# A change to a kernel

A Trainium2 kernel in raw Bass. Each change is traced through the code before it is run; then its result is given, and at the end why.

## The inputs

From the reference program:

~~~python
D_MODEL = 1024
BATCH = 1
SEQ = 512
DEPTH = 1
D_MIX = D_MODEL
N_GROUPS = 4
GROUP = D_MIX // N_GROUPS
HEAD_DIM = 64
LRU_BLOCKS = GROUP // HEAD_DIM
LRU_BLOCK_DIM = GROUP // LRU_BLOCKS
LRU_CONV = 4
LRU_C = 8.0
SC_CONV = 3
FOX_HEADS = GROUP // HEAD_DIM
NSA_HEADS = GROUP // HEAD_DIM
CMP_LEN = 32
CMP_STRIDE = 16
CMP_HIDDEN = 128
SLC_BLOCK = 64
SLC_TOPK = 16
WINDOW = 512
Q_BLOCK = 128
REL_BUCKETS = 32
REL_MAX_DIST = 128
D_FF = ((8 * D_MODEL // 3 + 255) // 256) * 256
NEG_INF = -1e30
BIG = 1e30
RMS_EPS = 1e-6
C_LRU_X = 0
C_LRU_G = C_LRU_X + GROUP
C_SC_B = C_LRU_G + GROUP
C_SC_C = C_SC_B + GROUP
C_SC_X = C_SC_C + GROUP
C_FOX_Q = C_SC_X + GROUP
C_FOX_K = C_FOX_Q + GROUP
C_FOX_V = C_FOX_K + GROUP
C_FOX_F = C_FOX_V + GROUP
C_NSA_Q = C_FOX_F + FOX_HEADS
C_NSA_KV = C_NSA_Q + GROUP
C_NSA_G = C_NSA_KV + 6 * HEAD_DIM
N_IN = C_NSA_G + 3 * NSA_HEADS
DEPTH_2 = 2
GRID_W = 64
CTX_LEN = 256
N_AB_LAYERS = (DEPTH_2 + 1) // 2
N_C_LAYERS = DEPTH_2 // 2
def setup_inputs(seed=0):
    out = dict(first_inputs(seed))
    for name, value in second_inputs(seed + 1).items():
        if name != "x":
            out[name + "_2"] = value
    return out
def setup_inputs(seed=0):
    import zlib
    import numpy as np
    out = dict(_drawn_inputs(seed))
    spreads = {}
    factors = {'lru_b_gates': 5.811,
     'fox_qk_norm': 3.736,
     'nsa_qk_norm': 3.867,
     'nsa_gate_bias': 8.0,
     'norm_ffn': 3.215,
     'norm1_g_2': 3.195,
     'rw_w2_2': 5.145,
     'rw_ln_w_2': 24.126,
     'rw_ln_b_2': 55.111,
     'mla_g_qa_2': 8.0,
     'mla_w_q_up_2': 2.976,
     'mla_g_kva_2': 6.112,
     'mla_g_q_2': 8.0,
     'mla_g_k_2': 8.0,
     'gqa_g_q_2': 8.0,
     'gqa_g_k_2': 8.0,
     'norm2_g_2': 3.938,
     'rw_k_k_2': 4.29,
     'router_b_2': 4.476}
    for name, (base, spread) in spreads.items():
        noise = np.random.default_rng([zlib.crc32(name.encode()), seed]).standard_normal(out[name].shape)
        drawn = base * np.exp(spread * noise) if base else spread * noise
        out[name] = jnp.asarray(drawn.astype(out[name].dtype))
    for name, factor in factors.items():
        out[name] = (out[name] * factor).astype(out[name].dtype)
    return out
~~~

## The kernel

This version passes the check below. Parts that the changes do not touch are left out, as marked.

~~~python
from contextlib import ExitStack, nullcontext
import numpy as np
import concourse.bass as bass
from concourse import mybir
P = 128
F32 = mybir.dt.float32
F32R = mybir.dt.float32r
U32 = mybir.dt.uint32
I32 = mybir.dt.int32
ALU = mybir.AluOpType
ACT = mybir.ActivationFunctionType
AX_X = mybir.AxisListType.X
# ... lines 13 to 16 left out
ALLTOK = CTX + SEQ
# ... lines 18 to 25 left out
CMP_LEN, CMP_STRIDE, CMP_HID = 32, 16, 128
# ... lines 27 to 88 left out
        self.order, self.at = [], 0
# ... lines 90 to 108 left out
class Norm(Stage):
    REST_BY_POOL = 5
    def __init__(self, k, src, dst, tiles, group, segs, gain, ones, shift=None, parts=None):
        super().__init__(k)
        self.src, self.dst, self.tiles, self.group = src, dst, tiles, group
        self.gain, self.ones, self.shift, self.parts = gain, ones, shift, parts
        self.first, self.end = segs[0][0], segs[-1][1]
        self.W = W = 256 if len(segs) == 2 else P
        self.blocks = [(a, a + W) for a in range(self.first, self.end, W)]
# ... lines 118 to 121 left out
        self.sums, self.roots = self.count("norm_sums", 1), self.count("norm_roots", 1)
# ... lines 123 to 143 left out
    def tensor(self, pe):
# ... lines 145 to 151 left out
        pe.drain().then_inc(self.sums[0], 1)
        pe.wait_ge(self.inverses[0], self.inverses[1] + 1)
        for j in range(len(self.blocks)):
            rows = slice(32 * j, 32 * j + 32)
            t_.matmul(self.kern.ps[4 + j][:, 0:self.width], ident[rows, 32 * j:32 * j + 1].broadcast_to([32, P]),
                      self.root(32 * j, 32 * j + 32), start=True, stop=True)
        pe.drain().then_inc(self.spread[0], 1)
    def scalar(self, act):
        s_, toks = self.nc.scalar, slice(self.first, self.end)
        for t in range(self.tiles):
            if t not in self.by_vector:
                s_.activation(self.dst[:, t, toks], self.src[:, t, toks], ACT.Square).then_inc(self.squares[0][0], 1)
        if self.ahead is not None:
            self.ahead.first_rounded(act)
        act.wait_ge(self.sums[0], self.sums[1] + 1)
        n = 32 * len(self.blocks)
        s_.activation(self.root(0, n), self.kern.ps[0][0:n, 0:self.width], ACT.Sqrt,
                      bias=self.kern.eps[0:n, 0:1]).then_inc(self.roots[0], 1)
        for t in range(self.tiles):
            if self.shift is not None:
                act.wait_ge(self.scaled[0], self.scaled[1] + t + 1)
                for a, b, _, _ in self.runs:
                    last = s_.activation(self.dst[:, t, a:b], self.dst[:, t, a:b], ACT.Identity, bias=self.shift(t, a))
# ... lines 175 to 177 left out
            if self.parts is not None:
                s_.activation(self.parts[0][:, t, :], self.dst[:, t, toks], ACT.Copy).then_inc(self.rounded[0], 1)
    def rest(self, eng, me, t):
        me.wait_ge(self.rounded[0], self.rounded[1] + t + 1)
        return eng.tensor_tensor(out=self.parts[1][:, t, :], in0=self.dst[:, t, self.first:self.end],
                                 in1=self.parts[0][:, t, :].bitcast(F32), op=ALU.subtract)
    def vector(self, dve):
        v, W, toks = self.nc.vector, self.W, slice(self.first, self.end)
# ... lines 186 to 208 left out
class Split(Stage):
    def __init__(self, k, src, hi, lo, tiles=KT, behind=None, divided=False):
        super().__init__(k)
        self.src, self.hi, self.lo, self.tiles = src, hi, lo, tiles
# ... lines 213 to 219 left out
    def scalar(self, act):
# ... lines 221 to 224 left out
        for t in range(self.tiles):
            if self.divided:
                self.behind.wait_divided(act, t)
            self.nc.scalar.activation(self.hi[:, t, :], self.src[:, t, :], ACT.Copy).then_inc(self.rounded[0], 1)
# ... lines 229 to 235 left out
class Project(Stage):
    def __init__(self, k, src, segs, tiles, out, at, gate=None, heads=False, source=None):
# ... lines 238 to 241 left out
        self.src, self.segs, self.tiles, self.out, self.gate, self.heads = src, segs, tiles, out, gate, heads
# ... lines 243 to 293 left out
    def round_tile(self, act, t):
# ... lines 295 to 298 left out
        self.nc.scalar.activation(self.w_hi[:, t % 2], self.tile_weights(self.kern.slots, t),
                                  ACT.Copy).then_inc(self.rounded[0], 1)
# ... lines 301 to 310 left out
    def scalar(self, act):
        ns = len(self.segs)
        for t in range(self.tiles + 2):
            if t < self.tiles and (t >= 2 or self.source is None):
                self.round_tile(act, t)
            for n in range((t - 2) * ns, (t - 1) * ns):
# ... lines 317 to 319 left out
                for x, dst in self.pieces(n):
                    last = self.nc.scalar.activation(dst, x, ACT.Copy)
# ... lines 322 to 339 left out
class TokenProject(Stage):
# ... lines 341 to 376 left out
    def scalar(self, act):
        for t in range(KT):
            self.source.wait_tile(act, t)
            self.nc.scalar.activation(self.parts[0][:, t, :], self.split_src[:, t, :], ACT.Copy).then_inc(self.rounded[0], 1)
# ... lines 381 to 390 left out
class Experts(Stage):
# ... lines 392 to 468 left out
    def scalar(self, act):
        nc, kern, ns = self.nc, self.kern, self.ns
        def body(i, chunks):
            def rounding(*items):
                for j in items:
                    item = self.first + j
                    kern.slot_ready(act, item, turn=i)
                    act.wait_ge(self.tally.sem("weights_used"), i * 6 + (item - 2))
                    nc.scalar.activation(kern.w_hi[:, item % 3, :], kern.slot(item), ACT.Copy).then_inc(self.rounded[0], 1)
            rounding(0, 1, 2)
            for v in range(chunks * ns):
# ... lines 480 to 493 left out
                for ft in (0, 1):
                    act.wait_ge(self.raw[0], u * 2 + (self.raw[1] + ft + 1))
                    nc.scalar.activation(kern.hidden[0][:, v % 2, ft, 0:b - a], kern.sigm[:, ft, 0:b - a],
                                         ACT.Copy).then_inc(self.hid_hi[0], 1)
        self.turns(act, body)
    def vector(self, dve):
        nc, kern, ns = self.nc, self.kern, self.ns
        def weights_rest(i, j, half):
            item, cols = self.first + j, slice(half * (SLOT_COLS // 2), (half + 1) * (SLOT_COLS // 2))
# ... lines 503 to 505 left out
            if half:
# ... lines 507 to 575 left out
class HeadNorm(Stage):
# ... lines 577 to 606 left out
    def scalar(self, act):
        nc, kern = self.nc, self.kern
        nc.scalar.activation(self.ident_r, kern.ident, ACT.Copy).then_inc(self.hot[0], 1)
# ... lines 610 to 618 left out
        for g, w in enumerate(self.widths):
            act.wait_ge(self.inv[0], self.inv[1] + g + 1)
            nc.scalar.activation(self.parts[:, g, 0, 0:w], self.root_of(g), ACT.Copy).then_inc(self.hi[0], 1)
# ... lines 622 to 738 left out
class Attention(Stage):
    def __init__(self, k, d, keys, kv_heads, per_kv, q_tiles, q, key, value, out, bias=None, factor=None, add=False, ada=None, ada_at=0):
        super().__init__(k)
        self.ada, self.ada_at = ada, ada_at
        self.d, self.keys, self.hk, self.g, self.nt = d, keys, kv_heads, per_kv, q_tiles
        self.q, self.key, self.value, self.out, self.bias, self.factor, self.add = q, key, value, out, bias, factor, add
        self.biased, self.probs, self.probs_t = k.biased, k.probs, k.probs_t
# ... lines 746 to 749 left out
        (self.staged, self.scores, self.maxed, self.exped, self.turned, self.copied, self.pv,
         self.outed) = (self.count(x, n) for x in names)
        self.kts = [(i, min(P, keys - i * P)) for i in range(-(-keys // P))]
# ... lines 753 to 755 left out
    def s_psum(self, par):
        return self.kern.psum[:, 2 * par:2 * par + 2, :].rearrange("p a b -> p (a b)")[:, 0:self.keys]
    def tensor(self, pe):
        nc, kern = self.nc, self.kern
        pt = kern.psum[:, 4:6, :].rearrange("p a b -> p (a b)")
        def scores(hk, u, par):
            pe.wait_ge(self.staged[0], u + (self.staged[1] + 1))
            s = self.s_psum(par)
            for a in range(0, self.keys, 512):
                b = min(a + 512, self.keys)
                last = nc.tensor.matmul(s[:, a:b], kern.q_stage[0:self.d, par, :], self.key(hk, a, b),
                                        start=True, stop=True)
            last.then_inc(self.scores[0], 1)
        def turn(hk, ahead):
            for v, (h, t, u, par) in enumerate(self.units(hk)):
                pe.wait_ge(self.exped[0], u + (self.exped[1] + 1))
                pe.wait_ge(self.copied[0], u + self.copied[1])
                for i, n in self.kts:
                    last = nc.tensor.transpose(pt[0:n, i * P:i * P + P], self.probs[:, par, i * P:i * P + n],
                                               kern.ident)
                last.then_inc(self.turned[0], 1)
                if ahead or v + 2 < self.per:
                    scores(hk + (v + 2) // self.per, u + 2, par)
                if self.ada is not None:
                    self.ada.products(pe, self.ada_at + u)
                    if self.ada_at + u:
                        self.ada.turn(pe, self.ada_at + u - 1)
                    if self.ada_at + u == self.ada.n - 1:
                        self.ada.turn(pe, self.ada_at + u)
                pe.wait_ge(self.copied[0], u + (self.copied[1] + 1))
                pe.wait_ge(self.outed[0], u + (self.outed[1] - 1))
                for i, n in self.kts:
                    last = nc.tensor.matmul(kern.ps[6 + par][:, 0:HD], self.probs_t[0:n, par, i * P:(i + 1) * P],
                                            self.value(i, n, hk), start=(i == 0), stop=(i == len(self.kts) - 1))
                last.then_inc(self.pv[0], 1)
        scores(0, 0, 0)
        scores(0, 1, 1)
        if self.ada is not None:
            for hk in range(self.hk):
                turn(hk, hk < self.hk - 1)
            return
        with pe.Fori(0, self.hk - 1) as hk:
            turn(hk, True)
        turn(self.hk - 1, False)
    def gpsimd(self, pool):
        with pool.Fori(0, self.hk) as hk:
            for h, t, u, par in self.units(hk):
                pool.wait_ge(self.scores[0], u + (self.scores[1] - 1))
                self.nc.gpsimd.tensor_copy(self.kern.q_stage[0:self.d, par, :], self.q(h, t)).then_inc(self.staged[0], 1)
    def scalar(self, act):
        nc, kern = self.nc, self.kern
        pt = kern.psum[:, 4:6, :].rearrange("p a b -> p (a b)")
        def exponentials(u, par):
            act.wait_ge(self.maxed[0], u + (self.maxed[1] + 1))
            act.wait_ge(self.outed[0], u + (self.outed[1] - 1))
            src = self.s_psum(par) if self.bias is None else self.biased[:, par, 0:self.keys]
            nc.scalar.activation(self.probs[:, par, 0:self.keys], src, ACT.Exp, bias=kern.neg_max[:, par:par + 1],
                                 accum_out=kern.row_sum[:, par:par + 1]).then_inc(self.exped[0], 1)
        def copy(u, par):
            act.wait_ge(self.turned[0], u + (self.turned[1] + 1))
            act.wait_ge(self.pv[0], u + (self.pv[1] - 1))
            n = self.kts[0][1]
            w = len(self.kts) * P
            nc.scalar.activation(self.probs_t[0:n, par, 0:w], pt[0:n, 0:w], ACT.Copy).then_inc(self.copied[0], 1)
        def turn(hk, ahead):
            for v, (h, t, u, par) in enumerate(self.units(hk)):
                copy(u, par)
                if ahead or v + 1 < self.per:
                    exponentials(u + 1, 1 - par)
                if self.ada is not None:
                    self.ada.copy(act, self.ada_at + u)
        exponentials(0, 0)
        if self.ada is not None:
            for hk in range(self.hk):
                turn(hk, hk < self.hk - 1)
            return
        with act.Fori(0, self.hk - 1) as hk:
            turn(hk, True)
        turn(self.hk - 1, False)
    def vector(self, dve):
        nc, kern = self.nc, self.kern
        def maximum(h, t, u, par):
            dve.wait_ge(self.scores[0], u + (self.scores[1] + 1))
            src = self.s_psum(par)
            if self.bias is not None:
                nc.vector.tensor_tensor(out=self.biased[:, par, 0:self.keys], in0=src, in1=self.bias(h, t), op=ALU.add)
                dve.drain()
                src = self.biased[:, par, 0:self.keys]
            nc.vector.reduce_max(kern.row_max[:, par:par + 1], src, AX_X)
            dve.drain()
            nc.vector.tensor_scalar(kern.neg_max[:, par:par + 1], kern.row_max[:, par:par + 1], -1.0, None,
                                    ALU.mult).then_inc(self.maxed[0], 1)
        def output(h, t, u, par):
            dve.wait_ge(self.pv[0], u + (self.pv[1] + 1))
            r, o = kern.row_inv[:, par:par + 1], kern.ps[6 + par][:, 0:HD]
            nc.vector.reciprocal(r, kern.row_sum[:, par:par + 1])
            dve.drain()
            if self.factor is not None:
                nc.vector.tensor_tensor(out=r, in0=r, in1=self.factor(h, t), op=ALU.mult)
                dve.drain()
            dst = self.out(h, t)
            if self.add:
                ins = nc.vector.scalar_tensor_tensor(out=dst, in0=o, scalar=r, in1=dst, op0=ALU.mult, op1=ALU.add)
            else:
                ins = nc.vector.tensor_scalar(dst, o, r, None, ALU.mult)
            ins.then_inc(self.outed[0], 1)
        def turn(hk, ahead):
            units = list(self.units(hk)) + (list(self.units(hk + 1))[0:2] if ahead else [])
            for v in range(self.per):
                if v + 2 < len(units):
                    maximum(*units[v + 2])
                if self.ada is not None and self.ada_at + units[v][2]:
                    self.ada.move(dve, self.ada_at + units[v][2] - 1)
                output(*units[v])
        first = list(self.units(0))
        maximum(*first[0])
        maximum(*first[1])
        if self.ada is not None:
            for hk in range(self.hk):
                turn(hk, hk < self.hk - 1)
            if self.ada_at + self.hk * self.per == self.ada.n:
                self.ada.move(dve, self.ada.n - 1)
            return
        with dve.Fori(0, self.hk - 1) as hk:
            turn(hk, True)
        turn(self.hk - 1, False)
class PairAttention(Stage):
    def __init__(self, k, units, copies, needs, out, groups, probs_at, at):
        super().__init__(k)
        self.units, self.copies, self.needs, self.out, self.groups = units, copies, needs, out, groups
        n = len(units)
        names = (("q_staged", len(copies)), ("scores_summed", n), ("max_ready", n), ("exp_done", n), ("probs_turned", n),
                 ("probs_copied", n), ("pv_summed", n // 2), ("head_out", n // 2))
        (self.staged, self.scores, self.maxed, self.exped, self.turned, self.copied, self.pv,
         self.outed) = (self.count(x, c) for x, c in names)
        self.inverted, self.inv_turned = self.count("norm_inverses", 1), self.count("blocks_turned", 1)
        self.inv_moved, self.spread = self.count("blocks_moved", 1), self.count("head_spread", len(groups))
        keys = max(u[1] for u in units)
        self.divided = self.count("heads_divided", len(groups))
        self.probs = k.part(probs_at, 2, keys)
        self.probs_t = k.part(at, 4, keys)
        self.sums = k.part(at + 4 * keys, n)
        self.rows = k.part(at + 4 * keys + n, P)
    def wait_values(self, eng):
        eng.wait_ge(self.pv[0], self.pv[1] + len(self.units) // 2)
    def wait_divided(self, eng, g):
        eng.wait_ge(self.divided[0], self.divided[1] + g + 1)
    def key_tiles(self, u):
        return range(self.units[u][1] // P)
    def score_bank(self, u):
        groups, keys, _ = self.units[u]
        banks = self.kern.psum[:, 2 * (u % 2):2 * (u % 2) + 2, :]
        if len(groups) == 2:
            return banks[:, :, 0:keys // 2]
        return banks.rearrange("p a b -> p (a b)")[:, 0:keys].rearrange("p (a b) -> p a b", a=1)
    def turned_bank(self, u):
        return self.kern.psum[:, 4 + 2 * (u % 2):6 + 2 * (u % 2), :].rearrange("p a b -> p (a b)")
    def out_bank(self):
        return self.kern.ps[7][:, 256:256 + P]
    def tensor(self, pe):
# ... lines 916 to 921 stand in the diff
                for a in range(0, n, 512):
                    b = min(a + 512, n)
                    last = t_.matmul(s[:, r, a:b], q, key[:, a:b], start=True, stop=True)
            last.then_inc(self.scores[0], 1)
        def turn(u):
            pe.wait_ge(self.exped[0], self.exped[1] + u + 1)
            if u >= 2:
                pe.wait_ge(self.copied[0], self.copied[1] + u - 1)
            if u % 2 and u >= 3:
                pe.wait_ge(self.outed[0], self.outed[1] + u // 2)
            for i in self.key_tiles(u):
                last = t_.transpose(self.turned_bank(u)[:, i * P:(i + 1) * P], self.probs[:, u % 2, i * P:(i + 1) * P], kern.ident)
            last.then_inc(self.turned[0], 1)
        def values(p):
            pe.wait_ge(self.copied[0], self.copied[1] + 2 * p + 2)
            tiles = self.key_tiles(2 * p)
            for i in tiles:
                for e in (0, 1):
                    u = 2 * p + e
                    last = t_.matmul(self.out_bank()[64 * e:64 * e + 64, :], self.units[u][2](i),
                                     self.probs_t[:, u % 4, i * P:(i + 1) * P], start=(i == 0), stop=(i == len(tiles) - 1))
# ... lines 943 to 954 stand in the diff
        pe.wait_ge(self.inv_moved[0], self.inv_moved[1] + 1)
        pe.wait_ge(self.outed[0], self.outed[1] + U // 2)
        for g, (pairs, _) in enumerate(self.groups):
            for i, p in enumerate(pairs):
                for e in (0, 1):
                    hot = kern.ident[0:U, 2 * p + e:2 * p + e + 1].broadcast_to([U, 64])
                    last = t_.matmul(kern.ps[g % 8][64 * e:64 * e + 64, i * P:(i + 1) * P], hot, self.rows[0:U, :], start=True,
                                     stop=True)
            last.then_inc(self.spread[0], 1)
    def gpsimd(self, pool):
        for dst, src in self.copies:
            self.nc.gpsimd.tensor_copy(dst, src).then_inc(self.staged[0], 1)
    def scalar(self, act):
        s_, U = self.nc.scalar, len(self.units)
        def exponentials(u):
            act.wait_ge(self.maxed[0], self.maxed[1] + u + 1)
            if u >= 2:
                act.wait_ge(self.turned[0], self.turned[1] + u - 1)
            groups, keys, _ = self.units[u]
            s_.activation(self.probs[:, u % 2, 0:keys].rearrange("p (r c) -> p r c", r=len(groups)), self.score_bank(u), ACT.Exp,
                          bias=self.kern.neg_max[:, u % 2:u % 2 + 1], accum_out=self.sums[:, u:u + 1]).then_inc(self.exped[0], 1)
        def copy(u):
            act.wait_ge(self.turned[0], self.turned[1] + u + 1)
            if u >= 4:
                act.wait_ge(self.pv[0], self.pv[1] + (u - 4) // 2 + 1)
            keys = self.units[u][1]
            s_.activation(self.probs_t[:, u % 4, 0:keys], self.turned_bank(u)[:, 0:keys], ACT.Copy).then_inc(self.copied[0], 1)
        exponentials(0)
        for u in range(U):
            if u + 1 < U:
                exponentials(u + 1)
            copy(u)
        act.wait_ge(self.inv_turned[0], self.inv_turned[1] + 1)
        s_.activation(self.rows[0:U, :], self.kern.ps[0][0:U, 0:P], ACT.Copy).then_inc(self.inv_moved[0], 1)
    def vector(self, dve):
        v, kern, U = self.nc.vector, self.kern, len(self.units)
        def maximum(u):
            dve.wait_ge(self.scores[0], self.scores[1] + u + 1)
            par = slice(u % 2, u % 2 + 1)
            v.reduce_max(kern.row_max[:, par], self.score_bank(u), mybir.AxisListType.XY)
            dve.drain()
            v.tensor_scalar(kern.neg_max[:, par], kern.row_max[:, par], -1.0, None, ALU.mult).then_inc(self.maxed[0], 1)
        def output(p):
            dve.wait_ge(self.pv[0], self.pv[1] + p + 1)
# ... lines 999 to 1009 stand in the diff
        for g, (pairs, dst) in enumerate(self.groups):
            dve.wait_ge(self.spread[0], self.spread[1] + g + 1)
            v.tensor_tensor(out=dst, in0=dst, in1=kern.ps[g % 8][:, 0:P * len(pairs)],
                            op=ALU.mult).then_inc(self.divided[0], 1)
class Turn(Stage):
    def __init__(self, k, groups):
        super().__init__(k)
        self.groups = groups
        self.turned = self.count("blocks_turned", len(groups))
        self.moved = self.count("blocks_moved", len(groups))
    def tensor(self, pe):
        for n, (blocks, _) in enumerate(self.groups):
            if n >= 4:
                pe.wait_ge(self.moved[0], self.moved[1] + n - 3)
            for i, x in enumerate(blocks):
                last = self.nc.tensor.transpose(self.kern.ps[n % 4][:, i * P:(i + 1) * P], x, self.kern.ident)
            last.then_inc(self.turned[0], 1)
    def scalar(self, act):
        for n, (blocks, dst) in enumerate(self.groups):
            act.wait_ge(self.turned[0], self.turned[1] + n + 1)
            self.nc.scalar.activation(dst, self.kern.ps[n % 4][:, 0:P * len(blocks)],
                                      ACT.Copy).then_inc(self.moved[0], 1)
class FromHbm(Stage):
    def __init__(self, k, pairs):
        super().__init__(k)
        self.beside(pairs)
class ConvMixers(Stage):
    def __init__(self, k, z, y, work):
        super().__init__(k)
        self.z, self.y = z, y
        self.xc, self.r, self.i, self.b, self.t, self.g = (work[:, n * 1024:(n + 1) * 1024].rearrange(
            "p (c t) -> p c t", c=2) for n in range(6))
        self.v = self.count("mixer_vector", 5)
        self.a = self.count("mixer_scalar", 5)
        self.p = self.count("mixer_gates", 1)
    def conv(self, dve, out, x, taps, w, lo):
        for sh in range(lo, taps):
            self.nc.vector.scalar_tensor_tensor(out=out[:, sh:SEQ], in0=x[:, 0:SEQ - sh], scalar=w(taps - 1 - sh),
                                                in1=out[:, sh:SEQ], op0=ALU.mult, op1=ALU.add)
            dve.drain()
    def vector(self, dve):
        v, C, z, sm = self.nc.vector, self.kern.const, self.z, self.kern.small
        for c in (0, 1):
            v.tensor_scalar(self.xc[:, c, :], z[:, c, :], C("lru_cw", c * 4 + 3), C("lru_cb", c), ALU.mult, ALU.add)
            dve.drain()
            self.conv(dve, self.xc[:, c, :], z[:, c, :], 4, lambda i, c=c: C("lru_cw", c * 4 + i), 1)
        lam = C("lru_lam", 0, 2)
        v.tensor_scalar(sm[:, 0:2], lam, -1.0, None, ALU.mult)
        dve.drain()
        v.tensor_tensor(out=sm[:, 2:4], in0=sm[:, 0:2], in1=lam, op=ALU.max)
        v.tensor_scalar(sm[:, 4:6], sm[:, 0:2], 0.0, None, ALU.max)
        dve.drain().then_inc(self.v[0], 1)
        for c in (0, 1):
            u = self.t[:, c, :]
            v.tensor_tensor(out=u, in0=z[:, 6 + c, :], in1=z[:, 8 + c, :], op=ALU.mult)
            dve.drain()
            s = self.g[:, c, :]
            v.tensor_scalar(s, u, C("sc_w", c * 3 + 2), None, ALU.mult)
            dve.drain()
            self.conv(dve, s, u, 3, lambda i, c=c: C("sc_w", c * 3 + i), 1)
            v.tensor_tensor(out=self.y[:, 2 + c, :], in0=s, in1=z[:, 4 + c, :], op=ALU.mult)
            dve.drain()
# ... lines 1072 to 1124 left out
class FoxRows(Stage):
    def __init__(self, k, toks, rows):
        super().__init__(k)
        self.toks, self.rows = toks, rows
# ... lines 1129 to 1134 left out
    def scalar(self, act):
        act.wait_ge(self.turned[0], self.turned[1] + 1)
        self.nc.scalar.activation(self.rows, self.kern.ps[0][0:4, :], ACT.Copy)
# ... lines 1138 to 1240 left out
class AdaBeside:
    def __init__(self, k, c_pad, mods, biases, units):
# ... lines 1243 to 1249 left out
        self.copied = self.count("ada_copied", units)
# ... lines 1251 to 1254 left out
    def rows(self, i):
# ... lines 1256 to 1258 left out
    def products(self, pe, i):
        w = self.kern.slot_ready(pe, self.first + i).rearrange("p (k c) -> p k c", k=KT)
        if i >= 2:
            pe.wait_ge(self.copied[0], self.copied[1] + i - 1)
        for half in (0, 1):
            for j in range(4):
                kt = 4 * half + j
                last = self.nc.tensor.matmul(self.bank(i)[32 * j:32 * j + 32, 0:256], self.c_pad[:, kt, :], w[:, kt, :],
                                             start=(half == 0), stop=(half == 1))
        last.then_inc(self.summed[0], 1)
        pe.drain().then_inc(self.tally.sem("weights_used"), 1)
    def turn(self, pe, i):
        pe.wait_ge(self.copied[0], self.copied[1] + i + 1)
        if i >= 1:
            pe.wait_ge(self.moved[0], self.moved[1] + i)
        for half in (0, 1):
            last = self.nc.tensor.matmul(self.kern.psum[:, 5, 2 * half:2 * half + 2],
                                         self.rows(i)[:, half * P:(half + 1) * P], self.kern.const("ada_sel", 0, 2),
                                         start=True, stop=True)
        last.then_inc(self.turned[0], 1)
    def copy(self, act, i):
# ... lines 1280 to 1282 left out
        self.nc.scalar.activation(self.rows(i), self.bank(i)[:, 0:256], ACT.Copy).then_inc(self.copied[0], 1)
# ... lines 1284 to 1311 left out
class LocalProject(Stage):
# ... lines 1313 to 1328 left out
    def move(self, eng, which):
        for n in range(which, len(self.groups), 2):
# ... lines 1331 to 1334 left out
            else:
                ins = self.nc.scalar.activation(dst, self.bank(n), ACT.Copy)
# ... lines 1337 to 1344 left out
        self.p, self.tiles, self.mu, self.tmp, self.tanh, self.sigm = p, tiles, mu, tmp, tanh, sigm
# ... lines 1346 to 1363 left out
class WkvPrep(Stage):
    def __init__(self, k, w, y, ksum):
# ... lines 1366 to 1372 left out
        self.sums = self.count("norm_sums", 1)
# ... lines 1374 to 1389 left out
    def tensor(self, pe):
# ... lines 1391 to 1396 left out
        last.then_inc(self.sums[0], 1)
# ... lines 1398 to 1414 left out
    def scalar(self, act):
        s_, w = self.nc.scalar, self.w
        for c in range(4):
            s_.activation(w.sq[:, c, :], w.k[:, c, :], ACT.Square, scale=w.csts[:, c * 8 + 4:c * 8 + 5]).then_inc(
                self.squares[0], 1)
        act.wait_ge(self.sums[0], self.sums[1] + 1)
        for s, (a, b) in enumerate(self.SEGS):
            last = s_.activation(w.root[0:32, a:b], self.sum_bank(s), ACT.Sqrt, bias=w.tiny[0:32, :])
# ... lines 1423 to 1425 left out
        for i, (kind, c, d, s) in enumerate(self.items):
            act.wait_ge(self.logits[0], self.logits[1] + i + 1)
            a, b = self.SEGS[s]
            dst = (w.sums, w.rate)[kind][:, 2 * c + d, a:b]
            s_.activation(dst[:, ::-1] if d else dst, self.bank(i), ACT.Sigmoid,
                          bias=w.csts[:, c * 8 + 2 * kind + d:c * 8 + 2 * kind + d + 1]).then_inc(self.sigmoids[0], 1)
    def vector(self, dve):
# ... lines 1433 to 1447 left out
        for c in range(4):
            dve.wait_ge(self.sigmoids[0], self.sigmoids[1] + 8 * c + 4)
            for d in (0, 1):
                x = w.sums[:, 2 * c + d, :]
# ... lines 1452 to 1458 left out
class Wkv(Stage):
# ... lines 1460 to 1472 left out
    def at(self, name, n, i=0):
# ... lines 1474 to 1497 left out
    def half(x, g):
# ... lines 1499 to 1509 left out
    def tensor(self, pe):
        t, w, psum = self.nc.tensor, self.w, self.kern.psum
        ident = self.kern.ident
        corners = ((0, 0), (1, 1), (0, 1), (1, 0))
        def step(n):
# ... lines 1515 to 1549 left out
            def half(lv, g):
# ... lines 1551 to 1590 left out
            for lv in range(self.LEVELS):
                half(lv, 0)
                half(lv, 1)
# ... lines 1594 to 1623 left out
    def scalar(self, act):
        s, w, psum = self.nc.scalar, self.w, self.kern.psum
        rate = float(np.exp(-0.5))
        def exps(n):
# ... lines 1628 to 1632 left out
            c1 = self.ordered(w.sums, n)
# ... lines 1634 to 1636 left out
        def step(n):
            act.wait_ge(*self.at("tokens", n))
            for bank, x in ((7, w.vr), (4, w.br), (5, w.kr)):
                s.activation(x, psum[:, bank, :], ACT.Copy)
            act.drain().then_inc(self.sem("token_rows"), 1)
            for lv in range(self.LEVELS):
                for g in (0, 1):
                    act.wait_ge(*self.at("level_half", n, 2 * lv + g))
                    s.activation(w.t1[:, g * 256:(g + 1) * 256], self.half_bank(g), ACT.Copy).then_inc(
# ... lines 1646 to 1649 left out
            for g in (0, 1):
                s.activation(self.half(w.wv, g), self.two_banks(2, g * P), ACT.Copy)
            act.drain().then_inc(self.sem("w_copied"), 1)
            for g in (0, 1):
                act.wait_ge(*self.at("u_summed", n, g))
                s.activation(w.uv[:, g * 256:(g + 1) * 256], self.half_bank(g), ACT.Copy).then_inc(self.sem("u_copied"), 1)
# ... lines 1656 to 1658 left out
    def vector(self, dve):
# ... lines 1660 to 1686 left out
        def step(n):
            def mask(i, dst, m, g):
                v.tensor_tensor(out=self.half(dst, g), in0=self.two_banks(*self.gram_at(i, g)), in1=spread(m), op=ALU.mult)
            for g in (0, 1):
# ... lines 1691 to 1694 left out
                v.tensor_tensor(out=self.half(w.xt, g), in0=self.half(w.lt, g), in1=spread(w.first_up), op=ALU.mult)
                dve.drain()
                v.tensor_tensor(out=self.half(w.x, g), in0=self.half(w.x, g), in1=spread(w.eye), op=ALU.add)
                v.tensor_tensor(out=self.half(w.xt, g), in0=self.half(w.xt, g), in1=spread(w.eye), op=ALU.add)
# ... lines 1699 to 1777 left out
class RwkvOut(Stage):
    def __init__(self, k, y, ksum, r, v, g, mean_ones, sum_ones, vecs, eps, tmp):
# ... lines 1780 to 1784 left out
        self.keys = self.count("keys_weighed", n)
        self.sums = self.count("norm_sums", n)
# ... lines 1787 to 1794 left out
    def tensor(self, pe):
# ... lines 1796 to 1800 left out
        for n in range(len(self.units)):
            _, _, (y, ks, r, v, g, tmp) = self.parts(n)
            pe.wait_ge(self.keys[0], self.keys[1] + n + 1)
            t.matmul(self.bank(n, 0), self.mean_ones, y, start=True, stop=True)
            t.matmul(self.bank(n, 1), self.sum_ones, ks, start=True, stop=True).then_inc(self.sums[0], 1)
# ... lines 1806 to 1813 left out
    def vector(self, dve):
        e = self.nc.vector
        def keys(n):
            c, _, (y, ks, r, v, g, tmp) = self.parts(n)
            e.scalar_tensor_tensor(out=ks, in0=ks, scalar=self.vecs[:, 8 + c:9 + c], in1=r, op0=ALU.mult, op1=ALU.mult)
            dve.drain().then_inc(self.keys[0], 1)
        def centre(n):
            c, _, (y, ks, r, v, g, tmp) = self.parts(n)
            dve.wait_ge(self.sums[0], self.sums[1] + n + 1)
# ... lines 1823 to 1837 left out
        keys(0)
        for n in range(len(self.units)):
            centre(n)
            if n + 1 < len(self.units):
                keys(n + 1)
# ... lines 1843 to 1845 left out
class Copy(Stage):
# ... lines 1847 to 1849 left out
    def scalar(self, act):
        for dst, src in self.pairs:
            self.nc.scalar.activation(dst, src, ACT.Copy)
# ... lines 1853 to 1857 left out
        self.tiles = N_EXP + self.over
        self.at = 21360
# ... lines 1860 to 1865 left out
        at, view = 0, {}
# ... lines 1867 to 1877 left out
class MoeFront(Stage):
    def __init__(self, k, h, parts, dst, segs, gate, tiles, rw, rb, m, source):
        super().__init__(k)
        self.source, source.ahead, self.flows = source, self, ("tensor", "scalar", "vector")
        self.h, self.tiles, self.rw, self.rb, self.m = h, tiles, rw, rb, m
# ... lines 1883 to 1885 left out
        self.copied = self.count("router_copied", 1)
# ... lines 1887 to 1912 left out
        at = [m.work_at]
# ... lines 1914 to 1917 left out
        self.scores, self.biased, self.sel = take(e), take(e), take(e)
        self.gt, self.eq, self.lost = take(4 * e), take(4 * e), take(e)
        self.sums, self.den = take(4 * n), take(n)
        self.over, self.ot, self.obase, self.owner = take(80), take(16), take(16), take(11)
        self.q, self.pos, self.both = take(e), take(e), take(2 * e)
# ... lines 1923 to 1927 left out
    def round_item(self, act, j):
        self.kern.slot_ready(act, self.first + j)
        self.nc.scalar.activation(self.w_hi[:, j, :], self.kern.slot(self.first + j), ACT.Copy).then_inc(self.rounded[0], 1)
# ... lines 1931 to 1948 left out
    def tensor(self, pe):
# ... lines 1950 to 1959 left out
        def token_scores():
            pe.wait_ge(self.copied[0], self.copied[1] + 1)
# ... lines 1962 to 2045 left out
    def scalar(self, act):
        s_, kern, n, W = self.nc.scalar, self.kern, self.n, self.W
        def row_tile(i):
# ... lines 2049 to 2052 left out
            for half, bank in enumerate(self.row_banks(i)):
                last = s_.activation(self.m.row_bufs[:, i % 2, half * 512:(half + 1) * 512], bank, ACT.Copy)
            last.then_inc(self.rows_moved[0], 1)
        def gates(v, ft):
# ... lines 2057 to 2060 left out
            s_.activation(self.sigm[:, ft, 0:c], self.gu_bank(0, ft)[:, 0:c], ACT.Sigmoid).then_inc(self.gate_sig[0], 1)
        def hidden_high(v, ft):
            c = self.segs[v][1] - self.segs[v][0]
            act.wait_ge(self.raw[0], self.raw[1] + 2 * v + ft + 1)
            s_.activation(self.hidden[0][:, v % 2, ft, 0:c], self.sigm[:, ft, 0:c], ACT.Copy).then_inc(self.hid_hi[0], 1)
        act.wait_ge(self.summed[0], self.summed[1] + 1)
        for j in range(n * P // W):
            last = s_.activation(self.turned_scores[:, j * W:(j + 1) * W], kern.ps[2][32 * j:32 * j + N_EXP, 0:W], ACT.Copy)
        last.then_inc(self.copied[0], 1)
        act.wait_ge(self.turned[0], self.turned[1] + 1)
        s_.activation(self.scores, kern.ps[5][:, 0:n * N_EXP], ACT.Sigmoid).then_inc(self.sig[0], 1)
# ... lines 2072 to 2079 left out
    def vector(self, dve):
# ... lines 2081 to 2125 left out
        tt(tiled(self.biased), tiled(self.scores), spread(self.rb, "s e", "s e", [n, N_EXP], s=1), ALU.add)
# ... lines 2127 to 2130 left out
        total(self.sums, self.biased.rearrange("p (g a) -> p g a", a=4))
        beaten(self.sums, n, self.lost[:, 0:4 * n])
        v.tensor_scalar(self.sums, self.lost[:, 0:4 * n], 1.0, None, ALU.is_lt)
        dve.drain()
        tt(self.sel.rearrange("p (g a) -> p g a", a=4), self.sel.rearrange("p (g a) -> p g a", a=4),
           spread(self.sums, "g s", "g s", [4 * n, 4], s=1), ALU.mult)
        dve.drain().then_inc(self.chosen[0], 1)
        tt(self.scores, self.scores, self.sel, ALU.mult)
        total(self.den, tiled(self.scores))
        v.reciprocal(self.den, self.den)
        dve.drain()
        tt(tiled(self.scores), tiled(self.scores), spread(self.den, "t s", "t s", [n, N_EXP], s=1), ALU.mult)
# ... lines 2143 to 2149 left out
        before = self.gt[:, 0:256].rearrange("p (a b) -> p a b", a=N_EXP)
# ... lines 2151 to 2190 left out
        for k in (0, 1):
            tt(pairs[:, k], tiled(self.pos), spread(self.pair[:, k * n:(k + 1) * n], "t s", "t s", [n, N_EXP], s=1),
               ALU.is_equal)
            tt(pairs[:, k], pairs[:, k], tiled(self.scores), ALU.mult)
# ... lines 2195 to 2211 left out
class SparseExperts(Stage):
# ... lines 2213 to 2247 left out
    def tensor(self, pe):
# ... lines 2249 to 2260 left out
        def gate_up(t):
# ... lines 2262 to 2265 left out
            for half in (0, 1):
                w = kern.slot_ready(pe, self.gu_item[t] + half).rearrange("p (k c) -> p k c", k=KT // 2)
                for k in range(KT // 2):
                    kt = half * (KT // 2) + k
# ... lines 2270 to 2280 left out
        def down(t):
            w = kern.slot_ready(pe, self.dn_item[t]).rearrange("p (k c) -> p k c", k=2)
            pe.wait_ge(self.hid[0], self.hid[1] + t + 1)
            for half, copied in ((0, self.y_act), (1, self.y_dve)):
                if t >= 1:
                    pe.wait_ge(copied[0], copied[1] + t)
                for k in (0, 1):
                    last = nc.tensor.matmul(ps[5 + half], self.ht[:, t % 2, k * P:(k + 1) * P],
                                            w[:, k, half * 512:(half + 1) * 512], start=(k == 0), stop=(k == 1))
# ... lines 2290 to 2300 left out
    def scalar(self, act):
        nc, ps, T = self.nc, self.kern.ps, self.T
        def tokens(t):
# ... lines 2304 to 2306 left out
            nc.scalar.activation(self.xt[:, t % 2, 0:512], ps[2], ACT.Copy).then_inc(self.xt_act[0], 1)
# ... lines 2308 to 2312 left out
        def rows_out(t):
# ... lines 2314 to 2317 left out
            nc.scalar.activation(self.y[:, t % 2, 0:512], ps[5], ACT.Copy).then_inc(self.y_act[0], 1)
        def hidden(t):
# ... lines 2320 to 2322 left out
            nc.scalar.activation(self.ht[:, t % 2, :], ps[4][:, 0:EXP_FF], ACT.Copy).then_inc(self.hid[0], 1)
# ... lines 2324 to 2386 left out
class Combine(Stage):
    def __init__(self, k, m, tiles, dst, gate):
        super().__init__(k)
        self.m, self.tiles, self.dst, self.gate, self.n = m, tiles, dst, gate, len(tiles)
# ... lines 2391 to 2396 left out
        self.rows = k.part(8320, 2, n, D)
    def bank(self, u, kt):
        return self.kern.ps[4 * (u % 2) + kt // 2][:, kt % 2 * 256:(kt % 2 + 1) * 256]
    def gpsimd(self, pool):
        for i in range(self.n):
            for j in (0, 1):
                pool.indirect_dma_start(self.rows[:, j, i, :], None, self.kern.A["y_rows"],
                                        bass.IndirectOffsetOnAxis(ap=self.m.pair_slot[:, j * self.n + i:j * self.n + i + 1],
                                                                  axis=0)).then_inc(self.landed[i][0], 16)
    def scalar(self, act):
        for i in range(self.n):
            s, base = self.landed[i]
            act.wait_ge(s, base + 32)
            self.nc.scalar.activation(self.rows[:, 0, i, :], self.rows[:, 0, i, :], ACT.Copy,
                                      scale=self.m.pair_weight[:, i:i + 1]).then_inc(self.weighed[0], 1)
    def vector(self, dve):
        for u in range(self.n // 2):
            for i in (2 * u, 2 * u + 1):
                dve.wait_ge(self.weighed[0], self.weighed[1] + i + 1)
                self.nc.vector.scalar_tensor_tensor(out=self.rows[:, 0, i, :], in0=self.rows[:, 1, i, :],
                                                    scalar=self.m.pair_weight[:, self.n + i:self.n + i + 1],
                                                    in1=self.rows[:, 0, i, :], op0=ALU.mult,
# ... lines 2419 to 2430 left out
    def tensor(self, pe):
        for u in range(self.n // 2):
            if u >= 2:
                pe.wait_ge(self.added[0], self.added[1] + u - 1)
            for half in (0, 1):
                i = 2 * u + half
                pe.wait_ge(self.joined[0], self.joined[1] + i + 1)
                for kt in range(KT):
                    last = self.nc.tensor.transpose(self.bank(u, kt)[:, half * P:(half + 1) * P],
                                                    self.rows[:, 0, i, kt * P:(kt + 1) * P], self.kern.ident)
            last.then_inc(self.turned[0], 1)
ARENA = 24000
class Kernel:
# ... lines 2444 to 2451 left out
        self.psum = ctx.enter_context(nc.psum_tensor("psum", [P, 8, 512], F32))
# ... lines 2453 to 2476 left out
    def const(self, name, at, n=1):
# ... lines 2478 to 2481 left out
    def slot_ready(self, pe, item, turn=0):
        pe.wait_ge(self.tally.sem(f"slot_{item % SLOTS}_loaded"), turn * 16 + 16 * (item // SLOTS + 1))
# ... lines 2484 to 2486 left out
    def part(self, at, *dims, parts=P, arena=None):
        n = int(np.prod(dims))
        assert at + n <= ARENA, (at, dims)
        v = (self.arena if arena is None else arena)[0:parts, at:at + n]
        if len(dims) == 1:
            return v
        names = "abc"[:len(dims)]
        return v.rearrange(f"p ({' '.join(names)}) -> p {' '.join(names)}", **{x: d for x, d in zip(names[1:], dims[1:])})
    def attention_buffers(self, at, keys):
        self.biased = self.part(at, 2, keys)
        self.probs = self.part(at + 2 * keys, 2, keys)
        self.probs_t = self.part(at + 4 * keys, 2, max(keys, P))
        return at + 4 * keys + 2 * max(keys, P)
# ... lines 2500 to 2582 left out
    def block_two(self):
# ... lines 2584 to 2628 left out
        at = [work]
# ... lines 2630 to 2656 left out
        w.sums, w.rate = (slot_flat[:, i * 6144:(i + 1) * 6144].rearrange("p (q t) -> p q t", q=8) for i in (0, 1))
# ... lines 2658 to 2665 left out
        w.at, w.rt = (self.rstd[:, 0, :], self.rstd[:, 1, :]), (self.rstd[:, 2, :], self.rstd[:, 3, :])
# ... lines 2667 to 2677 left out
        Copy(self, [(h[:, 4 + f, :], mla_t[:, f, :]) for f in range(4)])
# ... lines 2679 to 2697 left out
        half = ALLTOK // 2
        units, copies, needed = [], [], []
        for hk in range(GQA_KV):
            copies.append((k1[HD:P, hk, 0:half], k1[0:HD, hk, half:ALLTOK]))
            for f in (2 * hk, 2 * hk + 1):
                copies += [(q1[HD:P, i, :], q1[0:HD, i, :]) for i in (2 * f, 2 * f + 1)]
                for t in range(4):
                    for e in (0, 1):
                        units.append(([(q1[r * HD:(r + 1) * HD, 2 * f + e, t * P:(t + 1) * P], k1[r * HD:(r + 1) * HD, hk, 0:half])
# ... lines 2707 to 2720 left out
        tiles = list(range(segs[0][0] // P, ALLTOK // P))
# ... lines 2722 to 2801 left out
def fmaj(v, tiles=None):
# ... lines 2803 to 2805 left out
def rows(v):
# ... lines 2807 to 2811 left out
def bucket(d):
    exact = REL_BUCKETS // 2
    big = exact + (np.log(np.maximum(d, 1).astype(np.float32) / np.float32(exact)) / np.float32(np.log(REL_MAX / exact))
                   * np.float32(REL_BUCKETS - exact)).astype(np.int32)
    return np.where(d < exact, np.maximum(d, 0), np.minimum(big, REL_BUCKETS - 1))
# ... lines 2817 to 2824 left out
    at, cols = 0, []
# ... lines 2826 to 2856 left out
def host_block_one(i):
# ... lines 2858 to 2876 left out
    consts = [
# ... lines 2878 to 2885 left out
        ("fox_fb", rows(np.asarray(i["fox_f_bias"])[0])),
        ("fox_gq", rows(np.asarray(i["fox_qk_norm"])[0, 0])), ("fox_gk", rows(np.asarray(i["fox_qk_norm"])[0, 1])),
        ("nsa_gq", rows(np.asarray(i["nsa_qk_norm"])[0, 0])), ("nsa_gkc", rows(np.asarray(i["nsa_qk_norm"])[0, 1])),
        ("nsa_gks", rows(np.asarray(i["nsa_qk_norm"])[0, 2])), ("nsa_gkw", rows(np.asarray(i["nsa_qk_norm"])[0, 3])),
        ("cmp_w2", np.concatenate([np.asarray(i["nsa_cmp_w2"])[0, 0], np.asarray(i["nsa_cmp_w2"])[0, 1]], axis=1)),
        ("cmp_pos", rows(np.concatenate([np.asarray(i["nsa_cmp_pos"])[0, 0].T, np.asarray(i["nsa_cmp_pos"])[0, 1].T], axis=1))),
# ... lines 2892 to 2896 left out
    at = np.concatenate([bucket(np.arange(SEQ)), [0]])
# ... lines 2898 to 2900 left out
    end = CMP_STRIDE * np.arange(32)[None, None, :] + CMP_LEN - 1
    gap = P * np.arange(SEQ // P)[:, None, None] + p[None] - end
    cmp_bias = np.where((gap >= 0)[..., None], rel[bucket(np.maximum(gap, 0))], np.float32(NEG))
# ... lines 2904 to 2913 left out
def rope_tables(lead, half, repeat_cos=True):
    inv = (np.float32(ROPE_THETA) ** (-np.arange(half, dtype=np.float32) / half)).astype(np.float32)
    pos = np.arange(SEQ)
    axes = [(pos // GRID_W).astype(np.float32), (pos % GRID_W).astype(np.float32)]
    d = lead + 4 * half
    cos, sin, rot = np.ones((d, SEQ), np.float32), np.zeros((d, SEQ), np.float32), np.zeros((d, d), np.float32)
    for i, axis in enumerate(axes):
        ang = inv[:, None] * axis[None, :]
        for part in (0, 1):
            at = lead + 2 * half * i + half * part
            cos[at:at + half], sin[at:at + half] = np.cos(ang), np.sin(ang)
        for j in range(half):
            a = lead + 2 * half * i + j
            rot[a, a + half], rot[a + half, a] = -1.0, 1.0
# ... lines 2928 to 2930 left out
def host_block_two(i):
# ... lines 2932 to 2954 left out
    consts = [
# ... lines 2956 to 2959 left out
        ("mla_gq", rows(n("mla_g_q")[0])), ("mla_gk", rows(n("mla_g_k")[0])),
        ("gqa_gq", rows(n("gqa_g_q")[0])), ("gqa_gk", rows(n("gqa_g_k")[0])),
        ("mla_rot", rows(mla_rot)), ("gqa_rot", rows(gqa_rot)), ("place", rows(place)),
# ... lines 2963 to 3014 left out
~~~

## The check

Each version is built for the chip and then run in the instruction-level simulator with its race detector on. The run must end, and the outputs must be finite and agree with the reference within bounds. A version can fail by a data race, a semaphore race, a deadlock, NaN or inf, wrong values, a read of memory that it has not written, or a refusal by the build. The simulator fills memory that was never written with NaN and refuses most reads of bytes that still belong to an earlier tile.

## Change 1, to the kernel above

~~~diff
--- before.py
+++ after.py
@@ -916,6 +916,8 @@
         t_, kern, U = self.nc.tensor, self.kern, len(self.units)
         def scores(u):
             pe.wait_ge(self.staged[0], self.staged[1] + self.needs(u))
+            if u >= 2:
+                pe.wait_ge(self.exped[0], self.exped[1] + u - 1)
             groups, keys, _ = self.units[u]
             s, n = self.score_bank(u), keys // len(groups)
             for r, (q, key) in enumerate(groups):
@@ -943,12 +945,15 @@
             last.then_inc(self.pv[0], 1)
         scores(0)
         scores(1)
-        for u in range(U):
+        for u in range(0, U, 2):
             turn(u)
-            if u % 2 == 0 and u >= 2:
-                values(u // 2 - 1)
             if u + 2 < U:
                 scores(u + 2)
+            if u >= 2:
+                values(u // 2 - 1)
+            if u + 3 < U:
+                scores(u + 3)
+            turn(u + 1)
         values(U // 2 - 1)
         pe.wait_ge(self.inverted[0], self.inverted[1] + 1)
         t_.transpose(kern.ps[0][0:U, 0:P], self.sums, kern.ident).then_inc(self.inv_turned[0], 1)
@@ -999,11 +1004,13 @@
             v.tensor_copy(self.out(p), self.out_bank()).then_inc(self.outed[0], 1)
         maximum(0)
         maximum(1)
-        for u in range(U):
-            if u % 2 == 0 and u >= 2:
-                output(u // 2 - 1)
+        for u in range(0, U, 2):
             if u + 2 < U:
                 maximum(u + 2)
+            if u >= 2:
+                output(u // 2 - 1)
+            if u + 3 < U:
+                maximum(u + 3)
         dve.wait_ge(self.exped[0], self.exped[1] + U)
         v.reciprocal(self.sums, self.sums).then_inc(self.inverted[0], 1)
         output(U // 2 - 1)
~~~

### Trace

1. The hunks in order.
   - `scores(u)` gains `pe.wait_ge(self.exped[0], self.exped[1] + u - 1)` for u >= 2. It touches semaphore `exped` and guards score banks 0-1 (even u) and 2-3 (odd u).
   - The PE loop now takes pairs: `turn(u)`, `scores(u + 2)`, `values(u // 2 - 1)`, `scores(u + 3)`, `turn(u + 1)`. It touches banks 0-7, `turned`, `scores`, `pv`, and the waits on `copied` and `outed`.
   - The DVE loop now takes pairs: `maximum(u + 2)`, `output(u // 2 - 1)`, `maximum(u + 3)`. It touches `row_max`, `neg_max`, `maxed`, bank 7 columns 256-383, and `outed`.

2. Score banks. Before the change, `scores(u+2)` always came after `turn(u)`, whose `pe.wait_ge(self.exped[0], self.exped[1] + u + 1)` proved that exp(u) had read the bank. Now `scores(3)` is issued before `turn(1)`. Does anything keep it off banks 2-3 while ACT reads exp(1)? The added wait at u = 3 asks for exped >= 2, so exp(0) and exp(1) are complete. At `scores(2)` it asks for 1, at `scores(7)` for 6 (exp(5)), and at `scores(U-1)` for U-2 (exp(U-3)). Each is exactly the last reader of the same parity. DVE's `reduce_max` of that bank precedes `maxed`, which exp waits for. The overwrite is ordered.

3. `neg_max` and `row_max`, two columns by parity. Can `maximum(3)` overwrite column 1 before exp(1) has read it as bias? `maximum(3)` waits for scores >= 4. That increment sits on the last matmul of `scores(3)`, behind exped >= 2. So exp(1) has finished, and by maxed >= 2 the `tensor_scalar` that read `row_max` column 1 has finished too. `maximum(4)` needs scores >= 5, behind exped >= 3. The same chain covers the last pair. Inside `maximum` the drain between the two instructions is untouched.

4. PE, ACT and DVE by hand, looking for a cycle. ACT's order is exp0, exp1, copy0, exp2, copy1, exp3, copy2, exp4, copy3, and so on.
   - PE u = 0: `turn(0)` needs exped 1, given by exp0 after maxed 1. `scores(2)` needs exped 1. `scores(3)` needs exped 2, and exp1 needs only maxed 2 because its `turned` wait starts at u = 2. `turn(1)` needs exped 2.
   - DVE u = 0: max2 needs scores 3, max3 needs scores 4; both are issued without needing DVE beyond maxed 2.
   - PE u = 2: `turn(2)` needs exped 3 (exp2: maxed 3, turned 1, behind copy0) and copied 1. `scores(4)` needs exped 3. `values(0)` needs copied 2, from copy1 with turned 2. `scores(5)` needs exped 4, from exp3 with maxed 4 and turned 2. `turn(3)` needs exped 4, copied 2 and outed 1.
   - DVE u = 2: max4 needs scores 5, already issued ahead of `values(0)`. `output(0)` needs pv 1. max5 needs scores 6, issued before `turn(3)`.
   No cycle so far. The ordering max4 before `output(0)` is matched by `scores(4)` before `values(0)`.

5. A middle trip, u = 4. `turn(4)` needs exped 5 (exp4: maxed 5, turned 3, behind copy2) and copied 3. `scores(6)` needs exped 5. `values(1)` needs copied 4: copy3 needs turned 4, given by `turn(3)`, and exp4 ahead of it is done. `scores(7)` needs exped 6: exp5 needs maxed 6 (max5 done) and turned 4. Copy4, with turned 5 and pv 1, comes after exp5 on ACT and blocks nothing. `turn(5)` needs copied 4 and outed 2; `output(1)` stands behind max6, which needs scores 7, already issued. ACT copy6 needs pv 2, met by `values(1)`. For general even u, `scores(u+3)` needs exp(u+1), which needs turned u: `turn(u-1)` ended the previous trip. It never needs `turn(u+1)`, which comes later. The possible cycle closes there.

6. Last trip, u = U-2: `turn(U-2)`, no scores, `values(U//2-2)`, no scores, `turn(U-1)`. Then `values(U // 2 - 1)`. DVE does `output(U//2-2)`, then waits for exped U, which needs maxed U (all maxima issued by the trip U-4) and turned U-1. It gets there. Is U odd anywhere, making `turn(u + 1)` run past the list? The visible builder appends units by `for e in (0, 1)`, and `values(p)` already indexes 2p+1. The counts `n // 2` agree with that. For another caller the builder is left out, but pairs are assumed throughout the class.

7. Bank 7 is shared: odd `turned_bank` spans banks 6-7 and `out_bank` is bank 7 columns 256-383. The Trainium skill says different engines must not touch one bank and quadrant at the same time, whatever the columns.
   - PE `values(p)` against ACT copy(2p+1): `values(p)` waits for copied >= 2p+2, which includes that copy. The next odd transposes, `turn(2p+3)`, come after `values(p)` on PE.
   - PE `turn(2p+3)` against DVE `output(p)`: the wait is outed >= (2p+3)//2 = p+1. For turn(3) that is 1, for turn(5) it is 2.
   - ACT copy(2p+3) against DVE `output(p)`: copy waits for `turn(2p+3)`, itself behind outed p+1.
   - `values(p+1)` against `output(p)`: `turn(2p+3)` already passed that wait earlier on PE.
   All four orders survive the new positions. The accumulation starts with `start=(i == 0)`, and no transpose falls inside the group; its two halves lie in different quadrants.

8. Banks 4-5 and the SBUF rings. `turn(u)` waits for copied u-1, covering copy(u-2) in the even banks. exp(v) writes `probs[:, v % 2]` after turned v-1, so `turn(v-2)` has read it. Copy(u) reuses `probs_t[:, u % 4]` after pv (u-4)//2+1. `scores(u+3)` before `turn(u+1)` does not write these. None of these waits was removed.

9. New PE neighbours: `scores(2)` directly followed by `scores(3)`. Two-group scores use 64-row tiles for r = 0 and 1, and the skill warns that different row tiles must not write one bank together. r picks its own bank, 0/1 for even u and 2/3 for odd, so neighbours never share one. `turn(u+1)` followed by `turn(u+2)` writes 6-7 then 4-5, with all 128 rows.

10. Inputs and tail. `scores(u+3)` still waits on `self.staged` by `needs(u)`; the pool copies wait for nothing in this loop. Outputs move later relative to score reads, so a destination overlapping q would be written no earlier. In the tail the transpose into `ps[0]` waits on `inverted`, which follows exped U, so the last read of bank 0 is over. The spread matmuls wait for outed U // 2, and copied U was met by the final `values`.

11. Nothing found fails. The riskiest new access is `scores(u + 3)` overwriting its bank ahead of `turn(u + 1)`; it closes with `pe.wait_ge(self.exped[0], self.exped[1] + u - 1)`, and the same wait protects `neg_max`. The forecast is that the version passes.

Verdict before the run: it passes the check (chance of passing: 95 in 100).

### Result

The version passed the check. It also gave the right result on a Trainium2 chip.

## Why change 1 passed

A near version failed with a data race:

~~~text
PsumBankConflict: PSUM bank conflict (core 0): Activation READ(psum) and the earlier PE WRITE(psum) both use PSUM bank 7, partitions 0-31, and nothing orders them: the earlier instruction is PE instruction #4124 and engine Activation is only synchronized with PE instructions through #4123.
Prior Instruction I-5253 :  PE Matmult wait:S[probs_copied]>=96 out=[dt.float32@psum_set+3840:[[4096, 64], [1, 128]]] in=[dt.float32@arena_set+23040:[[24000, 128], [1, 128]], dt.float32@arena_set+17280:[[24000, 128], [1, 64]]] start_tensor_calc=True stop_tensor_calc=False tile_size=(128, 64) tile_position=(0, 0) 
[cut]
~~~

From that version to this one (the hunks that bear on the fault; 4 others are left out):

~~~diff
--- before.py
+++ after.py
@@ -929,32 +930,30 @@
             if u >= 2:
                 pe.wait_ge(self.copied[0], self.copied[1] + u - 1)
-            if u % 2 and u >= 5:
-                pe.wait_ge(self.outed[0], self.outed[1] + u // 2 - 1)
+            if u % 2 and u >= 3:
+                pe.wait_ge(self.outed[0], self.outed[1] + u // 2)
             for i in self.key_tiles(u):
                 last = t_.transpose(self.turned_bank(u)[:, i * P:(i + 1) * P], self.probs[:, u % 2, i * P:(i + 1) * P], kern.ident)
             last.then_inc(self.turned[0], 1)
-        def values(p, half):
+        def values(p):
+            pe.wait_ge(self.copied[0], self.copied[1] + 2 * p + 2)
             tiles = self.key_tiles(2 * p)
-            mid, end = len(tiles) // 2, len(tiles)
-            if half == 0:
-                pe.wait_ge(self.copied[0], self.copied[1] + 2 * p + 2)
-            for i in (tiles[:mid], tiles[mid:])[half]:
+            for i in tiles:
                 for e in (0, 1):
                     u = 2 * p + e
                     last = t_.matmul(self.out_bank()[64 * e:64 * e + 64, :], self.units[u][2](i),
-                                     self.probs_t[:, u % self.DEPTH, i * P:(i + 1) * P], start=(i == 0), stop=(i == end - 1))
-            if half:
-                last.then_inc(self.pv[0], 1)
+                                     self.probs_t[:, u % 4, i * P:(i + 1) * P], start=(i == 0), stop=(i == len(tiles) - 1))
+            last.then_inc(self.pv[0], 1)
         scores(0)
         scores(1)
-        for u in range(U):
+        for u in range(0, U, 2):
             turn(u)
-            if u >= 3:
-                values((u - 3) // 2, (u - 3) % 2)
             if u + 2 < U:
                 scores(u + 2)
-        values(U // 2 - 2, 1)
-        values(U // 2 - 1, 0)
-        values(U // 2 - 1, 1)
+            if u >= 2:
+                values(u // 2 - 1)
+            if u + 3 < U:
+                scores(u + 3)
+            turn(u + 1)
+        values(U // 2 - 1)
         pe.wait_ge(self.inverted[0], self.inverted[1] + 1)
         t_.transpose(kern.ps[0][0:U, 0:P], self.sums, kern.ident).then_inc(self.inv_turned[0], 1)
~~~

Bank 7 is the tightest place. Odd `turned_bank` spans banks 6-7, and `out_bank` is `ps[7][:, 256:256 + P]`. Once an odd `turn` is done, ACT's `copy` reads these banks, so `values` must not write until that copy ends.

The passing loop issues `values(u // 2 - 1)` after the even `turn(u)` and before `turn(u + 1)`. Its wait, `self.copied[1] + 2 * p + 2`, covers copy(2p+1), the last odd copy turned so far. Copy(2p+3) waits for the increment on `turn(2p+3)`, which PE issues after `values(p)`.

The near version called `values((u - 3) // 2, (u - 3) % 2)` right after `turn(u)`. At u = 3 this is values(0, 0) behind turn(3). It waits for two copies, while copy(3) needs only `turned` 4. With more than 512 keys copy(3) reads bank 7 too, and nothing orders that read against the matmul's write.

The message fits. The blamed PE #4124 is a starting matmul 64 partitions high with a wait on `probs_copied`, and ACT is ordered only through #4123, likely the last transpose of the odd turn. The ACT instruction is not printed, so copy(2p+3) is the likely one. The rule is a skill page's: two engines must be kept apart by bank and quadrant, even at different columns.

The trace in hindsight. The forecast was right. Step 7 decided it: it paired `values(p)` with copy(2p+1) and kept `turn(2p+3)` behind it, the order the near version broke.

Step 6 is false in "turned U-1": exp(U-1) waits for `self.turned[1] + u - 1`, which is U-2. The conclusion is unaffected, since the turn giving U-2 precedes it.

The question of odd U in step 6 rests partly on a left-out builder; the passed run settles it for the callers used. It also settles the absence of a deadlock there.

To carry over. When PE work that shares a PSUM bank with a transpose buffer is moved between turns, check which copy out of that bank is still outstanding at its new place, and whether its wait count includes that copy.
